# A change to a kernel

A Trainium2 kernel in raw Bass. Each change is traced through the code before it is run; then its result is given, and at the end why.

## The inputs

From the reference program:

~~~python
D_MODEL = 1024
BATCH = 1
SEQ = 256
DEPTH = 2
N_MEM = 256
DN_HEADS = 4
DN_DK = 128
DN_DV = 128
DN_CONV = 4
DN_CHUNK = 64
SWA_HEADS = 8
SWA_KV_HEADS = 2
SWA_DH = 64
WINDOW = 128
XA_HEADS = 4
XA_DH = 128
D_FF = 2816
N_BRANCH = 3
BRANCH_W = 512
DEEPNORM_ALPHA = (2 * DEPTH) ** 0.25
DEEPNORM_BETA = (8 * DEPTH) ** -0.25
LN_EPS = 1e-5
RMS_EPS = 1e-6
NEG_INF = -1e30
IN_SPLITS = (DN_HEADS * DN_DK, DN_HEADS * DN_DK, DN_HEADS * DN_DV, DN_HEADS, DN_HEADS,
             DN_HEADS * DN_DV, SWA_HEADS * SWA_DH, SWA_KV_HEADS * SWA_DH, SWA_KV_HEADS * SWA_DH,
             XA_HEADS * XA_DH, N_BRANCH * D_MODEL)
D_IN = sum(IN_SPLITS)
VALUE_SEGMENTS = (2, 8)
GROUP_WIDTH = D_MODEL // 4
N_GROUPS = 5
MIX_WIDTH = N_GROUPS * GROUP_WIDTH
POOL_WINDOWS = (2, 4, 8, 16)
POOL_CH = GROUP_WIDTH // len(POOL_WINDOWS)
CONV_WIDTH = 31
SHORT_CONV_WIDTH = 3
DIFF_HEADS = 4
DIFF_HEAD_DIM = GROUP_WIDTH // (2 * DIFF_HEADS)
MEM_HEADS = 4
Q_BLOCK = 128
PEER_HEADS = 8
def setup_inputs(seed=0):
    out = dict(first_inputs(seed))
    for name, value in second_inputs(seed + 1).items():
        if name != "x":
            out[name + "_2"] = value
    return out
def setup_inputs(seed=0):
    import zlib
    import numpy as np
    out = dict(_drawn_inputs(seed))
    spreads = {}
    factors = {'mem': 4.434,
     'mem_ln_g': 8.0,
     'mem_ln_b': 8.0,
     'dn_a_log': 2.8,
     'dn_norm_w': 8.0,
     'swa_sinks': 8.0,
     'w_mem_kv': 3.291,
     'conv_ln_g_2': 5.393,
     'conv_ln_b_2': 5.619,
     'diff_qk_norm_2': 5.92,
     'diff_subln_2': 6.026,
     'mem_norm_2': 4.252,
     'mem_qk_norm_2': 4.002,
     'group_norm_2': 2.775,
     'norm_ffn_2': 7.8}
    for name, (base, spread) in spreads.items():
        noise = np.random.default_rng([zlib.crc32(name.encode()), seed]).standard_normal(out[name].shape)
        drawn = base * np.exp(spread * noise) if base else spread * noise
        out[name] = __import__('jax').numpy.asarray(drawn.astype(out[name].dtype))
    for name, factor in factors.items():
        out[name] = (out[name] * factor).astype(out[name].dtype)
    return out
~~~

## The kernel

This version passes the check below. Parts that the changes do not touch are left out, as marked.

~~~python
import math
from contextlib import ExitStack
import numpy as np
import concourse.bass as bass
from concourse import mybir
F32 = mybir.dt.float32
U32 = mybir.dt.uint32
ALU = mybir.AluOpType
ACT = mybir.ActivationFunctionType
AX = mybir.AxisListType
P = 128
D = 1024
KC = D // P
T = 256
TT = T // P
# ... lines 16 to 18 left out
HEADS = 4
CHUNK = 64
SW_HEADS = 8
SW_DH = 64
# ... lines 23 to 26 left out
BLOCKS = 16
SLAB = BLOCKS * P
RING = 3
BANKS = 3
GU_SLABS = FC
# ... lines 32 to 37 stand in the diff
MEM_AT = FFN1_AT + GU_SLABS + DOWN_SLABS
WIN_AT = MEM_AT + MEM_SLABS
BR_AT = WIN_AT + WIN_SLABS
# ... lines 41 to 47 left out
LEVELS = (1, 2, 4, 8, 16, 32)
# ... lines 49 to 61 left out
class Signal:
    def __init__(self, sem, per_layer, before=0):
        self.sem, self.per_layer, self.before = sem, per_layer, before
    def at(self, layer, n):
        return layer * self.per_layer + (self.before + n)
class Steps:
    def __init__(self, eng, sem):
        self.eng, self.sem, self.n = eng, sem, 0
    def did(self, instruction):
        instruction.then_inc(self.sem, 1)
        self.n += 1
    def join(self):
        self.eng.wait_ge(self.sem, self.n)
def signals_of(nc, stack, prefix=""):
    def sem(name):
        return stack.enter_context(nc.semaphore(prefix + name))
    def sig(name, per_layer, before=0):
        return Signal(sem(name), per_layer, before)
    def in_turn(name, *counts):
        one, at, all_ = sem(name), 0, sum(counts)
# ... lines 82 to 87 left out
def first_block(nc, stack, bank, x_tok, x_in, x_rows, stream, wba, params, mem_rows, mem_ln, ln_rows, consts):
    sem, sig, in_turn = signals_of(nc, stack)
    with ExitStack() as ctx:
# ... lines 91 to 94 left out
        ring = sb("ring", RING, BLOCKS, P)
        hid = sb("hid", 24 * T)
        arena = sb("arena", 24 * T)
        ktail = sb("ktail", TT, 2, HEADS, P)
        o_sw = sb("o_sw", HEADS, T)
# ... lines 100 to 109 left out
        gates = hid[:, :].rearrange("p (r t) -> p r t", t=T)
# ... lines 111 to 113 left out
        prob = arena[:, 0:12 * T]
        probT = arena[:, 12 * T:24 * T].rearrange("p (b q) -> p b q", q=P)
# ... lines 116 to 120 left out
        xaq = sb("xaq", HEADS, T)
        swq = sb("swq", HEADS, T)
        kz = sb("kz", 2, T)
        vz = sb("vz", TT, 2, P)
        kmem = sb("kmem", HEADS, T)
        vmem = sb("vmem", TT, HEADS * P)
# ... lines 127 to 132 left out
        X = sb("X", TT, HEADS, P)
        Y = sb("Y", TT, HEADS, P)
        Q = sb("Q", TT, HEADS, P)
        qkT = sb("qkT", TT, HEADS, P)
        kbe = sb("kbe", TT, HEADS, P)
        gb = ktail[:, :, :, :, :].rearrange("p a j h c -> p (a j h c)").rearrange("p (r d) -> p r d", d=D)
        vb = sb("vb", TT, HEADS, P)
        qdec = sb("qdec", TT, HEADS, P)
        o_dn = kT
        o_xa = sb("o_xa", HEADS, T)
        silu_sb = o_sw
        sm = sb("sm", 8, 16)
# ... lines 145 to 147 left out
        u_sb = dec
# ... lines 149 to 151 left out
        def c_(name, n=P):
            return cst[:, CONST_AT[name]:CONST_AT[name] + n]
# ... lines 154 to 159 left out
        slab_done = sig("slab_done", SLABS, RING)
# ... lines 161 to 169 left out
        x_dve = sig("x_dve", 6, 2)
        x_act = sig("x_act", 6, 2)
# ... lines 172 to 178 stand in the diff
        a_shifted, a_plus1 = in_turn("ba_by_dve", 1, 1)
        gU_ready = sig("gU_ready", 1)
# ... lines 181 to 185 left out
        l2_done, tok_done, kk_done, uw_done = in_turn("delta_by_pe", 4, 4, 4, 4)
# ... lines 187 to 191 left out
        xy_ready = sig("xy_ready", 12)
        u_copied = sig("u_copied", 2)
# ... lines 194 to 201 left out
        xa_scores, xa_t, xa_o = in_turn("xa_by_pe", 4, 4, 2)
        xa_max, xa_p = in_turn("xa_by_dve", 4, 1)
        xa_exp, xa_tc, xa_br = in_turn("xa_by_act", 8, 4, 2)
        sw_scores, sw_t, sw_o = in_turn("sw_by_pe", 8, 6, 2)
        sw_masked, sw_max, sw_p = in_turn("sw_by_dve", 8, 1, 2)
        sw_exp, sw_tc, sw_br = in_turn("sw_by_act", 17, 6, 2)
        gate_sig = sig("gate_sig", 8)
        mg_read = sig("mg_read", 24)
        mg_ready = sig("mg_ready", 8)
# ... lines 211 to 218 stand in the diff
                sp.wait_ge(slab_done.sem, n + 1)
                sp.dma_start(ring[:, n % RING].rearrange("p b n -> p (b n)"),
                             stream[n]).then_inc(slab_loaded[n % RING].sem, 16)
            sp.dma_start(x[:, :, :], x_in).then_inc(x_loaded, 16)
            for n in range(RING):
# ... lines 224 to 237 left out
        def tensor(pe, during_last):
            mm = nc.tensor.matmul
            def slab(l, s):
                pe.wait_ge(slab_loaded[s % RING].sem, slab_loaded[s % RING].at(l, 16 * (s // RING + 1)))
                return ring[:, s % RING]
            def two_tiles(out, w, rhs):
                for half in range(2):
                    for k in range(KC):
                        last = mm(out[:, half * T:half * T + T], w[:, half * KC + k, :], rhs[:, k, :],
                                  start=(k == 0), stop=(k == KC - 1))
                return last
# ... lines 249 to 301 left out
            def ffn(l, f, at):
                for j in range(GU_SLABS):
                    w = slab(l, at + j)
                    out = bank[j % BANKS]
                    if j > 0 or (l == 0 and f == 0):
                        pe.wait_ge(hid_ready.sem, hid_ready.at(l, f * FC + j - BANKS + 1))
                        two_tiles(out, w, x).then_inc(slab_done.sem, 1)
# ... lines 309 to 331 left out
            for l in range(DEPTH):
                ffn(l, 0, FFN1_AT)
                for s in range(2):
                    w = slab(l, MEM_AT + s)
                    two_tiles(bank[s], w, mem_n).then_inc(slab_done.sem, 1)
# ... lines 337 to 354 left out
                        last = mm(stat[:, 8 * tt:8 * tt + 8], x[:, k, tt * P:tt * P + P], wba_sb[:, k, :],
                                  start=(k == 0), stop=(k == KC - 1))
# ... lines 357 to 370 stand in the diff
                        for k in range(KC):
                            last = mm(out[:, T + tt * P:T + tt * P + P], x[:, k, tt * P:tt * P + P],
                                      weights[:, KC + k, :], start=(k == 0), stop=(k == KC - 1))
                    last.then_inc(slab_done.sem, 1)
                for w in range(6):
                    project(w)
# ... lines 377 to 414 left out
                for rhs, b in ((kT, 3), (qT, 5)):
                    for tt in range(TT):
                        pe.wait_ge(tok_ready.sem, tok_ready.at(l, b - 3 + tt + 1))
                        for h in range(HEADS):
                            last = mm(bank[b + tt][:, h * P:h * P + P], kT[:, h, tt * P:tt * P + P],
# ... lines 420 to 427 stand in the diff
                            pe.wait_ge(a_ready.sem, a_ready.at(l, 4))
                        else:
                            pe.wait_ge(xy_ready.sem, xy_ready.at(l, 2 * lev))
                        for h in range(HEADS):
# ... lines 432 to 441 stand in the diff
                        for h in range(HEADS):
                            if lev < len(LEVELS) - 1:
                                mm(bank[dx][:, h * P:h * P + P], Y[:, tt, h], Q[:, tt, h], start=True, stop=True)
# ... lines 445 to 463 stand in the diff
                    if n == 0:
                        pe.wait_ge(wT_ready.sem, wT_ready.at(l, 2))
                        pe.wait_ge(u_copied.sem, u_copied.at(l, 2))
# ... lines 467 to 469 left out
                def scan_in(n):
# ... lines 471 to 481 left out
                    if n < 3:
                        for h in range(HEADS):
# ... lines 484 to 559 stand in the diff
                        w4 = slab(l, BR_AT + r // 4)
                    use = r // 2
                    if r % 2 == 0 and use >= BANKS:
                        pe.wait_ge(mg_read.sem, mg_read.at(l, 2 * (use - BANKS) + 2))
                    for k in range(4):
                        last = mm(bank[use % BANKS][:, (r % 2) * T:(r % 2) * T + T], w4[:, 4 * (r % 4) + k, :],
# ... lines 566 to 572 left out
        def scalar(act, step, during_last):
# ... lines 574 to 596 left out
            def ffn(l, f, at):
                for j in range(GU_SLABS):
                    act.wait_ge(slab_done.sem, slab_done.at(l, at + j + 1))
                    fn(silu_sb[:, j % BANKS, :], bank[j % BANKS][:, 0:T], ACT.Silu).then_inc(silu_ready.sem, 1)
# ... lines 601 to 609 left out
                    if j == GB_AT:
                        act.wait_ge(x_tok_ready.sem, x_tok_ready.at(l, 4 * f))
# ... lines 612 to 614 left out
            for l in range(DEPTH):
# ... lines 616 to 620 left out
                for s in range(2):
                    act.wait_ge(slab_done.sem, slab_done.at(l, MEM_AT + s + 1))
                    fn(kmem[:, 2 * s:2 * s + 2, :].rearrange("p h t -> p (h t)"), bank[s][:, :],
                       ACT.Copy).then_inc(mem_evac.sem, 1)
# ... lines 625 to 627 left out
                for mt in range(TT):
                    fn(vmem[:, mt, :], bank[2 if mt == 0 else 0][:, :], ACT.Copy).then_inc(mem_evac.sem, 1)
# ... lines 630 to 632 left out
                fn(tiny[:, 0, :].rearrange("p (t n) -> p t n", t=TT), ba[:, :, 0:HEADS],
                   ACT.Sigmoid).then_inc(beta_ready.sem, 1)
                step.did(fn(tiny[:, 2, :], tiny[:, 1, :], ACT.Abs))
                step.did(fn(tiny[:, 6, 0:HEADS], prm[:, A_LOG:A_LOG + HEADS], ACT.Exp))
                step.join()
                fn(tiny[:, 2, :], tiny[:, 2, :], ACT.Exp, scale=-1.0).then_inc(a_exp.sem, 1)
# ... lines 639 to 648 stand in the diff
                for w in range(6):
                    src = projected(w)
                    if w >= 3:
                        act.wait_ge(conv_done.sem, conv_done.at(l, 2 * (w - 3) + 2))
                    evac_done(fn(pad[:, w % 3, :, CONV_TAPS - 1:], src[:, :].rearrange("p (a t) -> p a t", a=2),
                                 ACT.Copy), w)
# ... lines 655 to 665 left out
                fn(egl[:, :, :], gsm[:, :, 2 * HEADS:4 * HEADS], ACT.Exp).then_inc(g_exps.sem, 1)
                for tt in range(TT):
                    act.wait_ge(dec_diff.sem, dec_diff.at(l, tt + 1))
                    fn(qdec[:, tt].rearrange("p h c -> p (h c)"), bank[3 + tt][:, :],
                       ACT.Exp).then_inc(qdec_exp.sem, 1)
                for tt in range(TT):
                    act.wait_ge(dec_diff.sem, dec_diff.at(l, tt + 1))
                    fn(dec[:, tt], dec[:, tt], ACT.Exp).then_inc(dec_exp.sem, 1)
# ... lines 674 to 688 left out
                for kv in range(2):
                    cols = slice(kv * SW_DH, (kv + 1) * SW_DH)
                    last = fn(vz[:, :, kv, cols],
                              src[:, T:2 * T].rearrange("p (t c) -> p t c", t=TT)[:, :, cols], ACT.Copy)
                    if kv == 0:
# ... lines 694 to 735 stand in the diff
                act.wait_ge(o_copied.sem, o_copied.at(l, 2))
                fn(lt[:, :, :, :].rearrange("p a h c -> p (a h c)"), o_dn[:, :, :].rearrange("p h t -> p (h t)"),
                   ACT.Square).then_inc(o_squared.sem, 1)
                act.wait_ge(sw_max.sem, sw_max.at(l, 1))
                for h in range(SW_HEADS):
                    for qt in range(TT):
                        a, b = (0, P) if qt == 0 else (P, 3 * P)
                        n = SW_HEADS * qt + h
                        part = prob[:, h * 3 * P + a:h * 3 * P + b]
# ... lines 745 to 765 stand in the diff
                    by_channel(l, 1, tt, 1 + 2 * tt, x, *norm_params(l, 1))
                ffn(l, 1, FFN2_AT)
# ... lines 768 to 771 left out
        def vector(dve, step, during_last):
# ... lines 773 to 781 left out
            def residual(l, n, tt, half, end):
                if l == 0 and n == 0:
                    dve.wait_ge(in_loaded, IN_ALL)
                else:
                    dve.wait_ge(x_tok_ready.sem, x_tok_ready.at(l, 2 * n + tt - 1))
# ... lines 787 to 831 left out
            def last_rows(tt):
# ... lines 833 to 837 left out
                v.tensor_tensor(row, row, gb[:, 1, 0:HALF], ALU.add).then_inc(rows_by_dve, 1)
# ... lines 839 to 865 left out
            for l in range(DEPTH):
# ... lines 867 to 906 left out
                    last = v.tensor_tensor(bdiag[:, tt], heads("ident"), row(0, tt), ALU.mult)
# ... lines 908 to 953 left out
                dve.wait_ge(x_tok_ready.sem, x_tok_ready.at(l, 2))
# ... lines 955 to 988 left out
                for tt in range(TT):
                    step.did(v.tensor_tensor(Y[:, tt], heads("ident"), lt[:, tt], ALU.subtract))
                    dve.wait_ge(lq_done.sem, lq_done.at(l, tt + 1))
                    v.tensor_tensor(X[:, tt], heads("ident"), bank[3 + tt][:, :].rearrange("p (h c) -> p h c", h=HEADS),
# ... lines 993 to 999 stand in the diff
                    for tt in range(TT):
                        dx, dy = (5, 6) if tt == 0 else (3, 4)
                        dve.wait_ge(ld_done.sem, ld_done.at(l, 2 * lev - 2 + tt + 1))
                        dve.wait_ge(xy_ready.sem, xy_ready.at(l, 2 * lev))
                        for m, b in ((X, dx), (Y, dy)):
                            if m is X and lev == len(LEVELS) - 1:
                                continue
                            flat = m[:, tt].rearrange("p h c -> p (h c)")
                            last = v.tensor_tensor(flat, flat, bank[b][:, :], ALU.subtract)
# ... lines 1009 to 1014 stand in the diff
                    v.tensor_scalar(wT[:, tt].rearrange("p h c -> p (h c)"), bank[5 + tt][:, :], -1.0, None,
                                    ALU.mult).then_inc(wT_ready.sem, 1)
                def new_values(n):
                    tt, half = n // 2, n % 2
                    dve.wait_ge(ws_done.sem, ws_done.at(l, n + 1))
                    dve.wait_ge(u_copied.sem, u_copied.at(l, tt + 1))
                    rows = slice(half * CHUNK, P)
                    v.tensor_tensor(v_new[rows].rearrange("p h c -> p (h c)"), u_sb[rows, tt].rearrange("p h c -> p (h c)"),
                                    bank[3][rows, :], ALU.add).then_inc(vnew_ready.sem, 1)
                def new_state(n):
# ... lines 1025 to 1027 left out
                    for h in range(HEADS):
                        at = HEADS * half + h
                        last = v.scalar_tensor_tensor(states[(n + 1) % 2][:, h], states[half][:, h], egl[:, tt, at:at + 1], bank[4][:, h * P:h * P + P],
                                                      ALU.mult, ALU.add)
# ... lines 1032 to 1061 stand in the diff
                for qt in range(TT):
                    step.did(v.tensor_reduce(sm[:, 0, SW_HEADS * qt:SW_HEADS * qt + SW_HEADS], parts[qt], AX.X, ALU.max))
                step.join()
                sink = prm[:, SINKS:SINKS + SW_HEADS].unsqueeze(1).broadcast_to([P, TT, SW_HEADS])
# ... lines 1066 to 1077 left out
                for qt in range(TT):
                    r = sm[:, 7, SW_HEADS * qt:SW_HEADS * qt + SW_HEADS].unsqueeze(2).broadcast_to(
                        [P, SW_HEADS, P if qt == 0 else 2 * P])
                    v.tensor_tensor(parts[qt], parts[qt], r, ALU.mult).then_inc(sw_p.sem, 1)
# ... lines 1082 to 1089 left out
                for r in range(3 * KC):
                    j, n = r // 3, r % 3
                    dve.wait_ge(slab_done.sem, slab_done.at(l, BR_AT + r // 4 + 1))
                    dve.wait_ge(gate_sig.sem, gate_sig.at(l, j + 1))
                    half = bank[(r // 2) % BANKS][:, (r % 2) * T:(r % 2) * T + T]
                    dst = merged[:, j, :] if n == 0 else conv[:, j % 2, :]
                    v.tensor_tensor(dst, gates[:, r, :], half, ALU.mult).then_inc(mg_read.sem, 1)
# ... lines 1097 to 1108 left out
        def gpsimd(pool, step):
            g = nc.gpsimd
            for l in range(DEPTH):
                for n in range(3):
                    pool.wait_ge(gb_loaded.sem, gb_loaded.at(l, 16 * (n + 1)))
                    for tt in range(TT):
# ... lines 1115 to 1121 left out
                        g.tensor_tensor(row, row, gb[:, 1, part], ALU.add).then_inc(rows_by_pool if final else x_tok_ready.sem, 1)
# ... lines 1123 to 1136 left out
MIX_BANKS = 2
# ... lines 1138 to 1140 left out
MIX_USES = 12
# ... lines 1142 to 1189 left out
def second_block(nc, stack, bank, x_tok, stream, params, mem_rows, consts, keys, ffn_rows, peer_uv, out, rows_by_dve, rows_by_pool,
                 first_ident):
    sem, sig, in_turn = signals_of(nc, stack, "b_")
    with ExitStack() as ctx:
# ... lines 1194 to 1204 left out
        sm = sb("sm2", 8, 16)
# ... lines 1206 to 1222 left out
        ring = sb("ring2", RING2, BLOCKS, P)
# ... lines 1224 to 1237 left out
        kz = arena[:, 40 * T:48 * T].rearrange("p (n k) -> p n k", k=T)
# ... lines 1239 to 1253 left out
        def c_(name):
            return cst[:, C2_AT[name]:C2_AT[name] + P]
# ... lines 1256 to 1276 left out
        slab_done = sig("slab_done", SLABS2, RING2)
# ... lines 1278 to 1288 left out
        stream_free = [sig(f"stream_free{b}", len(range(b, MIX_USES, MIX_BANKS))) for b in range(MIX_BANKS)]
# ... lines 1290 to 1375 left out
        def tensor(pe):
            mm = nc.tensor.matmul
            tr = nc.tensor.transpose
            def slab(l, s):
                n = l * SLABS2 + s
                pe.wait_ge(slab_loaded[n % RING2], 16 * (n // RING2 + 1))
                return ring[:, n % RING2]
# ... lines 1383 to 1395 left out
            def two_tiles(out_, w, rhs):
                for half in range(2):
                    for k in range(KC):
                        last = mm(out_[:, half * T:half * T + T], w[:, half * KC + k, :], rhs[:, k, :],
                                  start=(k == 0), stop=(k == KC - 1))
                return last
# ... lines 1402 to 1413 left out
            for l in range(DEPTH):
                def project(u):
                    if u >= MIX_BANKS:
                        pe.wait_ge(stream_free[u % MIX_BANKS].sem, stream_free[u % MIX_BANKS].at(l, u // MIX_BANKS))
                    if u == S_DV:
                        project_values(l, u, xn)
                        return
                    src = memg if u == S_MEMK else xn
                    two_tiles(bank[u % MIX_BANKS], slab(l, u), src).then_inc(slab_done.sem, 1)
# ... lines 1423 to 1506 left out
                for h in range(DF_HEADS):
                    for b in range(4):
                        qt, kt = b // 2, b % 2
# ... lines 1510 to 1524 left out
                def outputs(dst, vz, pT):
                    for i in range(GT):
                        for qt in range(TT):
                            terms = [(h, kt) for h in (2 * i, 2 * i + 1) for kt in range(TT)]
# ... lines 1529 to 1547 left out
                for h in range(MA_HEADS):
                    for b in range(4):
                        qt, kt = b // 2, b % 2
# ... lines 1551 to 2181 left out
                    v.tensor_scalar(diag[:, n % DIAGS, :], c_("ident"), dots[:, tt, k:k + 1], soft[:, h % 2, tt, k:k + 1],
                                    ALU.mult, ALU.mult).then_inc(diag_ready.sem, 1)
# ... lines 2184 to 2262 left out
def slab_stream(a):
# ... lines 2264 to 2267 left out
    for l in range(DEPTH):
        for at, name in ((FFN1_AT, "ffn1"), (FFN2_AT, "ffn2")):
# ... lines 2270 to 2273 left out
        kv = np.asarray(a["w_mem_kv"][l])
# ... lines 2275 to 2320 left out
def slab_stream_2(a):
    slabs = np.empty((DEPTH, SLABS2 + 1, P, BLOCKS, P), np.float32)
    def two_tiles(w):
        return tiles_of(w).transpose(1, 0, 2, 3).reshape(P, BLOCKS, P)
    def by_chunk(w):
        return w.reshape(KC, P, GROUP).transpose(1, 0, 2).reshape(P, BLOCKS, P)
    for l in range(DEPTH):
        w = np.asarray(a["w_in_2"][l])
        kv = np.asarray(a["w_mem_kv_2"][l])
        at = {S_POOL: 0, S_CONV: 256, S_GATE: 512, S_DQ: 768, S_DK: 1024, S_H: 1536, S_BG: 1792, S_CG: 2048, S_UM: 2304}
# ... lines 2331 to 2344 left out
        for at, name in ((M_NORM, "norm_mix_2"), (M_MEM, "mem_norm_2"), (M_PSCALE, "pool_scale_2"),
                         (M_CG, "conv_ln_g_2"), (M_CB, "conv_ln_b_2"), (M_GROUP, "group_norm_2")):
            cols = by_partition(a[name][l])
            o[:, at:at + cols.shape[1]] = cols
        for at, name, taps in ((M_DW, "conv_dw_2", TAPS), (M_SW, "sconv_w_2", S_TAPS)):
            o[:, at:at + GT * taps] = np.asarray(a[name][l]).reshape(taps, GT, P).transpose(2, 1, 0).reshape(P, GT * taps)
        for at, g in ((M_DQ, a["diff_qk_norm_2"][l][0]), (M_DK, a["diff_qk_norm_2"][l][1]), (M_SUB, a["diff_subln_2"][l]),
                      (M_MQ, a["mem_qk_norm_2"][l][0]), (M_MK, a["mem_qk_norm_2"][l][1])):
# ... lines 2353 to 2386 left out
        bank = [ctx.enter_context(nc.psum_tensor(f"bank{i}", [P, 512], F32)) for i in range(8)]
# ... lines 2388 to 2430 left out
~~~

## The check

Each version is built for the chip and then run in the instruction-level simulator with its race detector on. The run must end, and the outputs must be finite and agree with the reference within bounds. A version can fail by a data race, a semaphore race, a deadlock, NaN or inf, wrong values, a read of memory that it has not written, or a refusal by the build. The simulator fills memory that was never written with NaN and refuses most reads of bytes that still belong to an earlier tile. The race detector takes semaphore waits and drains, with what follows from them, as order. Queue order serves between TensorE's matmuls and transposes, except in the row-tile case below; on another engine it does not order a compute instruction's write after an earlier compute instruction's read, whatever the distance. It also counts as data races, when nothing orders them, two engines on one PSUM bank and 32-partition quadrant, reads included; two matmuls from different row tiles of one tiling mode into one bank and quadrant; and two Pool instructions in which different Q7 cores both read or both write the same 16 partitions, the cores being counted from each operand's start partition. A wait on an engine's compute instruction covers its earlier compute instructions. Most reads of SBUF or PSUM bytes last written under another tensor's name are refused, padding included.

## Change 1, to the kernel above

~~~diff
--- before.py
+++ after.py
@@ -32,6 +32,9 @@
 DOWN_SLABS = KC * FC // BLOCKS
 MEM_SLABS = 4
 WIN_SLABS = 25
+GATES_FROM = 13
+STREAM_BANK = [w % BANKS for w in range(GATES_FROM)] + [w % 2 for w in range(GATES_FROM, WIN_SLABS)]
+STREAM_USE = [STREAM_BANK[:w].count(STREAM_BANK[w]) for w in range(WIN_SLABS)]
 BR_SLABS = 6
 OUT_SLABS = 4
 FFN1_AT = 0
@@ -172,7 +175,7 @@
         x_tok_ready = sig("x_tok_ready", 6)
         mem_evac = sig("mem_evac", 4)
         ba_done = sig("ba_done", 1)
-        stream_free = [sig(f"stream_free{b}", len(range(b, WIN_SLABS, BANKS))) for b in range(BANKS)]
+        stream_free = [sig(f"stream_free{b}", STREAM_BANK.count(b)) for b in range(BANKS)]
         conv_done = sig("conv_done", 12)
         silu_done = sig("silu_done", 12)
         beta_ready, a_exp, a_ln = in_turn("ba_by_act", 1, 1, 1)
@@ -211,8 +214,7 @@
         zeroed = sem("zeroed")
         rows_by_dve = sem("rows_by_dve")
         rows_by_pool = sem("rows_by_pool")
-        ATT = [0, 1, 2, 6]
-        SWA = [2, 6, 0, 1]
+        ATT = (2, 7)
         def sync(sp, during_last):
             sp.sem_inc(slab_done.sem, RING)
             def fetch(n):
@@ -357,14 +359,14 @@
                 last.then_inc(ba_done.sem, 1)
                 def project(w):
                     weights = slab(l, WIN_AT + w)
+                    out = bank[STREAM_BANK[w]]
                     if w < BANKS:
                         pe.wait_ge(mem_evac.sem, mem_evac.at(l, 4))
                     else:
-                        pe.wait_ge(stream_free[w % BANKS].sem, stream_free[w % BANKS].at(l, w // BANKS))
+                        pe.wait_ge(stream_free[STREAM_BANK[w]].sem, stream_free[STREAM_BANK[w]].at(l, STREAM_USE[w]))
                     if w != 12:
-                        two_tiles(bank[w % BANKS], weights, x).then_inc(slab_done.sem, 1)
+                        two_tiles(out, weights, x).then_inc(slab_done.sem, 1)
                         return
-                    out = bank[w % BANKS]
                     for k in range(KC):
                         mm(out[:, 0:T], weights[:, k, :], x[:, k, :], start=(k == 0), stop=(k == KC - 1))
                     for tt in range(TT):
@@ -420,8 +422,18 @@
                                       rhs[:, h, tt * P:tt * P + P], start=True, stop=True)
                         last.then_inc(kk_done.sem, 1)
                 project(12)
-                w = 13
-                for lev in range(len(LEVELS)):
+                def gate_half(i):
+                    w = GATES_FROM + i // 2
+                    out = bank[STREAM_BANK[w]][:, i % 2 * T:i % 2 * T + T]
+                    if i % 2 == 0:
+                        slab(l, WIN_AT + w)
+                        pe.wait_ge(stream_free[STREAM_BANK[w]].sem, stream_free[STREAM_BANK[w]].at(l, STREAM_USE[w]))
+                    weights = ring[:, (WIN_AT + w) % RING]
+                    for k in range(KC):
+                        last = mm(out, weights[:, i % 2 * KC + k, :], x[:, k, :], start=(k == 0), stop=(k == KC - 1))
+                    if i % 2 == 1:
+                        last.then_inc(slab_done.sem, 1)
+                def level_left(lev):
                     pe.wait_ge(lt_ready.sem, lt_ready.at(l, lev + 1))
                     for tt in range(TT):
                         if lev == 0:
@@ -432,10 +444,7 @@
                             rhs = c_("ident") if lev == 0 else X[:, tt, h]
                             last = mm(bank[3 + tt][:, h * P:h * P + P], lt[:, tt, h], rhs, start=True, stop=True)
                         last.then_inc(lq_done.sem, 1)
-                    project(w)
-                    w += 1
-                    if lev == 0:
-                        continue
+                def level_update(lev):
                     for tt in range(TT):
                         pe.wait_ge(lq_copied.sem, lq_copied.at(l, 2 * lev))
                         dx, dy = (5, 6) if tt == 0 else (3, 4)
@@ -445,19 +454,67 @@
                             last = mm(bank[dy][:, h * P:h * P + P], Q[:, tt, h], Y[:, tt, h],
                                       start=True, stop=True)
                         last.then_inc(ld_done.sem, 1)
-                    project(w)
-                    w += 1
-                pe.wait_ge(xy_ready.sem, xy_ready.at(l, 12))
-                for tt in range(TT):
-                    for h in range(HEADS):
-                        last = mm(bank[3 + tt][:, h * P:h * P + P], Y[:, tt, h], vb[:, tt, h], start=True, stop=True)
-                    last.then_inc(uw_done.sem, 1)
-                for tt in range(TT):
-                    for h in range(HEADS):
-                        last = mm(bank[5 + tt][:, h * P:h * P + P], kbe[:, tt, h], Y[:, tt, h], start=True, stop=True)
-                    last.then_inc(uw_done.sem, 1)
-                project(w)
-                assert w == WIN_SLABS - 1
+                def xa_scores_of(h):
+                    if h == 0:
+                        pe.wait_ge(stream_free[2].sem, stream_free[2].at(l, STREAM_BANK.count(2)))
+                    if h >= 2:
+                        pe.wait_ge(xa_exp.sem, xa_exp.at(l, 2 * (h - 1)))
+                    for qt in range(TT):
+                        last = mm(bank[ATT[h % 2]][:, qt * T:qt * T + T], xaq[:, h, qt * P:qt * P + P],
+                                  kmem[:, h, :], start=True, stop=True)
+                    last.then_inc(xa_scores.sem, 1)
+                def xa_transposes(h):
+                    if h < 2:
+                        pe.wait_ge(xa_p.sem, xa_p.at(l, 1))
+                    else:
+                        pe.wait_ge(xa_tc.sem, xa_tc.at(l, h - 1))
+                    for b in range(4):
+                        qt, mt = b // 2, b % 2
+                        last = nc.tensor.transpose(bank[ATT[h % 2]][:, b * P:b * P + P],
+                                                   prob[:, (2 * h + qt) * T + mt * P:(2 * h + qt) * T + mt * P + P],
+                                                   c_("ident"))
+                    last.then_inc(xa_t.sem, 1)
+                def xa_output(pair):
+                    pe.wait_ge(xa_tc.sem, xa_tc.at(l, 4))
+                    for h in (2 * pair, 2 * pair + 1):
+                        for qt in range(TT):
+                            at = (h % 2) * T + qt * P
+                            for mt in range(TT):
+                                last = mm(bank[ATT[pair]][:, at:at + P], vmem[:, mt, h * P:h * P + P],
+                                          probT[:, 4 * h + 2 * qt + mt, :], start=(mt == 0), stop=(mt == 1))
+                    last.then_inc(xa_o.sem, 1)
+                def sw_scores_of(h):
+                    i, kv = h % 4, h // 4
+                    if h < 2:
+                        pe.wait_ge(xa_br.sem, xa_br.at(l, h + 1))
+                    else:
+                        pe.wait_ge(sw_masked.sem, sw_masked.at(l, h - 1))
+                    out = bank[ATT[h % 2]]
+                    mm(out[:, 0:P], swq[:, i, 0:P], kz[:, kv, 0:P], start=True, stop=True)
+                    mm(out[:, P:3 * P], swq[:, i, P:2 * P], kz[:, kv, :], start=True,
+                       stop=True).then_inc(sw_scores.sem, 1)
+                def sw_transposes(grp):
+                    if grp < 2:
+                        pe.wait_ge(sw_p.sem, sw_p.at(l, 2))
+                    else:
+                        pe.wait_ge(sw_tc.sem, sw_tc.at(l, grp - 1))
+                    for b in range(4):
+                        n = 4 * grp + b
+                        last = nc.tensor.transpose(bank[ATT[grp % 2]][:, b * P:b * P + P],
+                                                   prob[:, n * P:n * P + P], c_("ident"))
+                    last.then_inc(sw_t.sem, 1)
+                def sw_output(pair):
+                    pe.wait_ge(sw_tc.sem, sw_tc.at(l, 6))
+                    for i in (2 * pair, 2 * pair + 1):
+                        out = bank[ATT[pair]]
+                        for qt in range(TT):
+                            at = (i % 2) * T + qt * P
+                            terms = [(kv, kt, 3 * (i + 4 * kv) + (0 if qt == 0 else 1 + kt))
+                                     for kv in range(2) for kt in range(qt + 1)]
+                            for n, (kv, kt, b) in enumerate(terms):
+                                last = mm(out[:, at:at + P], vz[:, kt, kv, :], probT[:, b, :],
+                                          start=(n == 0), stop=(n == len(terms) - 1))
+                    last.then_inc(sw_o.sem, 1)
                 def scan_out(n):
                     tt = n // 2
                     pe.wait_ge(s_ready.sem, s_ready.at(l, n + 1))
@@ -484,76 +541,92 @@
                             last = mm(bank[4][:, h * P:h * P + P], ktail[:, tt, half, h], v_new[:, h],
                                       start=True, stop=True)
                         last.then_inc(s_done.sem, 1)
-                for b in range(BANKS):
-                    uses = stream_free[b].per_layer
-                    pe.wait_ge(stream_free[b].sem, stream_free[b].at(l, uses))
+                level_left(0)
+                xa_scores_of(0)
+                xa_scores_of(1)
+                gate_half(0)
+                level_left(1)
+                gate_half(1)
+                level_update(1)
+                xa_scores_of(2)
+                xa_scores_of(3)
+                gate_half(2)
+                level_left(2)
+                gate_half(3)
+                level_update(2)
+                gate_half(4)
+                level_left(3)
+                gate_half(5)
+                level_update(3)
+                xa_transposes(0)
+                xa_transposes(1)
+                gate_half(6)
+                level_left(4)
+                gate_half(7)
+                level_update(4)
+                xa_transposes(2)
+                xa_transposes(3)
+                gate_half(8)
+                level_left(5)
+                xa_output(0)
+                gate_half(9)
+                level_update(5)
+                xa_output(1)
+                gate_half(10)
+                pe.wait_ge(xy_ready.sem, xy_ready.at(l, 12))
+                for tt in range(TT):
+                    for h in range(HEADS):
+                        last = mm(bank[3 + tt][:, h * P:h * P + P], Y[:, tt, h], vb[:, tt, h], start=True, stop=True)
+                    last.then_inc(uw_done.sem, 1)
+                for tt in range(TT):
+                    for h in range(HEADS):
+                        last = mm(bank[5 + tt][:, h * P:h * P + P], kbe[:, tt, h], Y[:, tt, h], start=True, stop=True)
+                    last.then_inc(uw_done.sem, 1)
+                sw_scores_of(0)
+                sw_scores_of(1)
+                gate_half(11)
                 scan_out(0)
-                for h in range(HEADS):
-                    for qt in range(TT):
-                        last = mm(bank[ATT[h]][:, qt * T:qt * T + T], xaq[:, h, qt * P:qt * P + P],
-                                  kmem[:, h, :], start=True, stop=True)
-                    last.then_inc(xa_scores.sem, 1)
+                gate_half(12)
                 scan_in(0)
+                sw_scores_of(2)
+                sw_scores_of(3)
                 scan_out(1)
-                pe.wait_ge(xa_p.sem, xa_p.at(l, 1))
-                for h in range(HEADS):
-                    for b in range(4):
-                        qt, mt = b // 2, b % 2
-                        last = nc.tensor.transpose(bank[ATT[h]][:, b * P:b * P + P],
-                                                   prob[:, (2 * h + qt) * T + mt * P:(2 * h + qt) * T + mt * P + P],
-                                                   c_("ident"))
-                    last.then_inc(xa_t.sem, 1)
+                gate_half(13)
                 scan_in(1)
+                sw_scores_of(4)
+                sw_scores_of(5)
                 scan_out(2)
-                for pair in range(2):
-                    pe.wait_ge(xa_tc.sem, xa_tc.at(l, 4))
-                    for h in (2 * pair, 2 * pair + 1):
-                        for qt in range(TT):
-                            at = (h % 2) * T + qt * P
-                            for mt in range(TT):
-                                last = mm(bank[pair][:, at:at + P], vmem[:, mt, h * P:h * P + P],
-                                          probT[:, 4 * h + 2 * qt + mt, :], start=(mt == 0), stop=(mt == 1))
-                    last.then_inc(xa_o.sem, 1)
+                gate_half(14)
                 scan_in(2)
+                sw_scores_of(6)
+                sw_scores_of(7)
                 scan_out(3)
-                for h in range(SW_HEADS):
-                    i, kv = h % 4, h // 4
-                    if h < 4:
-                        pe.wait_ge(xa_br.sem, xa_br.at(l, 2))
-                    else:
-                        pe.wait_ge(sw_masked.sem, sw_masked.at(l, h - 4 + 1))
-                    out = bank[SWA[h % 4]]
-                    mm(out[:, 0:P], swq[:, i, 0:P], kz[:, kv, 0:P], start=True, stop=True)
-                    mm(out[:, P:3 * P], swq[:, i, P:2 * P], kz[:, kv, :], start=True,
-                       stop=True).then_inc(sw_scores.sem, 1)
+                gate_half(15)
                 scan_in(3)
+                gate_half(16)
                 pe.wait_ge(o_squared.sem, o_squared.at(l, 1))
                 for i in range(2):
                     mm(bank[3 + i][:, :], c_("mean_dv"), lt[:, i].rearrange("p h c -> p (h c)"),
                        start=True, stop=True).then_inc(o_ms.sem, 1)
-                pe.wait_ge(sw_p.sem, sw_p.at(l, 2))
-                for grp in range(6):
-                    if grp >= 4:
-                        pe.wait_ge(sw_tc.sem, sw_tc.at(l, grp - 4 + 1))
-                    for b in range(4):
-                        n = 4 * grp + b
-                        last = nc.tensor.transpose(bank[SWA[grp % 4]][:, b * P:b * P + P],
-                                                   prob[:, n * P:n * P + P], c_("ident"))
-                    last.then_inc(sw_t.sem, 1)
-                pe.wait_ge(sw_tc.sem, sw_tc.at(l, 6))
-                for i in range(4):
-                    out = bank[i // 2]
-                    for qt in range(TT):
-                        at = (i % 2) * T + qt * P
-                        terms = [(kv, kt, 3 * (i + 4 * kv) + (0 if qt == 0 else 1 + kt))
-                                 for kv in range(2) for kt in range(qt + 1)]
-                        for n, (kv, kt, b) in enumerate(terms):
-                            last = mm(out[:, at:at + P], vz[:, kt, kv, :], probT[:, b, :],
-                                      start=(n == 0), stop=(n == len(terms) - 1))
-                    if i % 2 == 1:
-                        last.then_inc(sw_o.sem, 1)
+                gate_half(17)
+                gate_half(18)
+                gate_half(19)
+                sw_transposes(0)
+                sw_transposes(1)
+                gate_half(20)
+                sw_transposes(2)
+                sw_transposes(3)
+                gate_half(21)
+                sw_transposes(4)
+                sw_transposes(5)
+                gate_half(22)
+                sw_output(0)
+                sw_output(1)
+                gate_half(23)
                 pe.wait_ge(o_ready.sem, o_ready.at(l, 1))
                 pe.wait_ge(sw_br.sem, sw_br.at(l, 2))
+                for b in range(2):
+                    pe.wait_ge(stream_free[b].sem, stream_free[b].at(l, STREAM_BANK.count(b)))
                 branch = (o_dn, o_sw, o_xa)
                 for r in range(3 * KC):
                     if r % 4 == 0:
@@ -639,10 +712,10 @@
                 act.wait_ge(a_plus1.sem, a_plus1.at(l, 1))
                 fn(tiny[:, 4, :], tiny[:, 3, :], ACT.Ln).then_inc(a_ln.sem, 1)
                 def evac_done(instruction, w):
-                    instruction.then_inc(stream_free[w % BANKS].sem, 1)
+                    instruction.then_inc(stream_free[STREAM_BANK[w]].sem, 1)
                 def projected(w):
                     act.wait_ge(slab_done.sem, slab_done.at(l, WIN_AT + w + 1))
-                    return bank[w % BANKS]
+                    return bank[STREAM_BANK[w]]
                 def silu_tile(t):
                     act.wait_ge(conv_done.sem, conv_done.at(l, t + 1))
                     fn((kT, qT, vT)[t // 4][:, t % 4, :], conv[:, t % 2, :], ACT.Silu).then_inc(silu_done.sem, 1)
@@ -694,42 +767,72 @@
                         step.did(last)
                 evac_done(last, 12)
                 def gate_raw(w):
-                    r = 2 * (w - 13)
+                    r = 2 * (w - GATES_FROM)
                     evac_done(fn(gates[:, r:r + 2, :].rearrange("p r t -> p (r t)"), projected(w)[:, :], ACT.Copy), w)
-                gate_raw(13)
-                for lev in range(1, len(LEVELS)):
+                def copy_left(lev):
                     for tt in range(TT):
                         act.wait_ge(lq_done.sem, lq_done.at(l, 2 * lev + tt + 1))
                         fn(Q[:, tt].rearrange("p h c -> p (h c)"), bank[3 + tt][:, :],
                            ACT.Copy).then_inc(lq_copied.sem, 1)
-                    gate_raw(12 + 2 * lev)
-                    gate_raw(13 + 2 * lev)
-                for tt in range(TT):
-                    act.wait_ge(uw_done.sem, uw_done.at(l, tt + 1))
-                    fn(u_sb[:, tt].rearrange("p h c -> p (h c)"), bank[3 + tt][:, :],
-                       ACT.Copy).then_inc(u_copied.sem, 1)
-                gate_raw(24)
-                act.wait_ge(x_tok_ready.sem, x_tok_ready.at(l, 2))
-                for h in range(HEADS):
+                def xa_exps(h):
                     act.wait_ge(xa_max.sem, xa_max.at(l, h + 1))
                     for qt in range(TT):
                         n = 2 * h + qt
-                        fn(prob[:, n * T:n * T + T], bank[ATT[h]][:, qt * T:qt * T + T], ACT.Exp,
+                        fn(prob[:, n * T:n * T + T], bank[ATT[h % 2]][:, qt * T:qt * T + T], ACT.Exp,
                            bias=sm[:, 1, n:n + 1], scale=P ** -0.5,
                            accum_out=sm[:, 2, n:n + 1]).then_inc(xa_exp.sem, 1)
-                for h in range(HEADS):
+                def xa_copy(h):
                     act.wait_ge(xa_t.sem, xa_t.at(l, h + 1))
-                    fn(probT[:, 4 * h:4 * h + 4, :].rearrange("p b q -> p (b q)"), bank[ATT[h]][:, :],
+                    fn(probT[:, 4 * h:4 * h + 4, :].rearrange("p b q -> p (b q)"), bank[ATT[h % 2]][:, :],
                        ACT.Copy).then_inc(xa_tc.sem, 1)
+                def xa_branch(pair):
+                    act.wait_ge(xa_o.sem, xa_o.at(l, pair + 1))
+                    fn(o_xa[:, 2 * pair:2 * pair + 2, :].rearrange("p h t -> p (h t)"), bank[ATT[pair]][:, :],
+                       ACT.Copy).then_inc(xa_br.sem, 1)
                 def copy_o(tt):
                     act.wait_ge(o_done.sem, o_done.at(l, tt + 1))
                     fn(o_dn[:, :, tt * P:tt * P + P], bank[5][:, :].rearrange("p (h c) -> p h c", h=HEADS),
                        ACT.Copy).then_inc(o_copied.sem, 1)
+                def sw_copy(grp):
+                    act.wait_ge(sw_t.sem, sw_t.at(l, grp + 1))
+                    fn(probT[:, 4 * grp:4 * grp + 4, :].rearrange("p b q -> p (b q)"), bank[ATT[grp % 2]][:, :],
+                       ACT.Copy).then_inc(sw_tc.sem, 1)
+                def sw_branch(pair):
+                    act.wait_ge(sw_o.sem, sw_o.at(l, pair + 1))
+                    fn(o_sw[:, 2 * pair:2 * pair + 2, :].rearrange("p h t -> p (h t)"), bank[ATT[pair]][:, :],
+                       ACT.Copy).then_inc(sw_br.sem, 1)
+                def gate_sigmoid(j):
+                    fn(gates[:, 3 * j:3 * j + 3, :], gates[:, 3 * j:3 * j + 3, :],
+                       ACT.Sigmoid).then_inc(gate_sig.sem, 1)
+                act.wait_ge(x_tok_ready.sem, x_tok_ready.at(l, 2))
+                xa_exps(0)
+                xa_exps(1)
+                copy_left(1)
+                gate_raw(13)
+                xa_exps(2)
+                xa_exps(3)
+                copy_left(2)
+                gate_raw(14)
+                copy_left(3)
+                gate_raw(15)
+                xa_copy(0)
+                xa_copy(1)
+                copy_left(4)
+                gate_raw(16)
+                xa_copy(2)
+                xa_copy(3)
+                copy_left(5)
+                xa_branch(0)
+                gate_raw(17)
+                xa_branch(1)
+                for tt in range(TT):
+                    act.wait_ge(uw_done.sem, uw_done.at(l, tt + 1))
+                    fn(u_sb[:, tt].rearrange("p h c -> p (h c)"), bank[3 + tt][:, :],
+                       ACT.Copy).then_inc(u_copied.sem, 1)
+                gate_raw(18)
+                gate_raw(19)
                 copy_o(0)
-                for pair in range(2):
-                    act.wait_ge(xa_o.sem, xa_o.at(l, pair + 1))
-                    fn(o_xa[:, 2 * pair:2 * pair + 2, :].rearrange("p h t -> p (h t)"), bank[pair][:, :],
-                       ACT.Copy).then_inc(xa_br.sem, 1)
+                gate_raw(20)
                 copy_o(1)
                 act.wait_ge(s_done.sem, s_done.at(l, 3))
                 rows_of_gain(l, 1)
@@ -745,21 +848,30 @@
                         fn(part, part, ACT.Exp, bias=sm[:, 1, n:n + 1],
                            accum_out=sm[:, 2, n:n + 1]).then_inc(sw_exp.sem, 1)
                 fn(sm[:, 5, :], sm[:, 4, :], ACT.Exp).then_inc(sw_exp.sem, 1)
+                gate_raw(21)
                 for i in range(2):
                     act.wait_ge(o_ms.sem, o_ms.at(l, i + 1))
                     fn(Y[:, i].rearrange("p h c -> p (h c)"), bank[3 + i][:, :], ACT.Sqrt,
                        bias=eps[:, 1:2]).then_inc(o_std.sem, 1)
-                for grp in range(6):
-                    act.wait_ge(sw_t.sem, sw_t.at(l, grp + 1))
-                    fn(probT[:, 4 * grp:4 * grp + 4, :].rearrange("p b q -> p (b q)"), bank[SWA[grp % 4]][:, :],
-                       ACT.Copy).then_inc(sw_tc.sem, 1)
-                for j in range(KC):
-                    fn(gates[:, 3 * j:3 * j + 3, :], gates[:, 3 * j:3 * j + 3, :],
-                       ACT.Sigmoid).then_inc(gate_sig.sem, 1)
-                for pair in range(2):
-                    act.wait_ge(sw_o.sem, sw_o.at(l, pair + 1))
-                    fn(o_sw[:, 2 * pair:2 * pair + 2, :].rearrange("p h t -> p (h t)"), bank[pair][:, :],
-                       ACT.Copy).then_inc(sw_br.sem, 1)
+                gate_raw(22)
+                sw_copy(0)
+                sw_copy(1)
+                gate_sigmoid(0)
+                gate_sigmoid(1)
+                sw_copy(2)
+                sw_copy(3)
+                gate_sigmoid(2)
+                gate_sigmoid(3)
+                gate_raw(23)
+                sw_copy(4)
+                sw_copy(5)
+                gate_sigmoid(4)
+                gate_sigmoid(5)
+                sw_branch(0)
+                sw_branch(1)
+                gate_sigmoid(6)
+                gate_raw(24)
+                gate_sigmoid(7)
                 root_table()
                 for tt in range(TT):
                     scaled(l, 1, tt)
@@ -993,7 +1105,7 @@
                                     ALU.subtract).then_inc(xy_ready.sem, 1)
                 step.join()
                 level_part(1)
-                for lev in range(1, len(LEVELS)):
+                def level_step(lev):
                     if lev < len(LEVELS) - 1:
                         dve.wait_ge(lq_done.sem, lq_done.at(l, 2 * lev + 2))
                         level_part(lev + 1)
@@ -1009,6 +1121,27 @@
                             if m is X:
                                 step.did(last)
                         last.then_inc(xy_ready.sem, 1)
+                def xa_max_of(h):
+                    dve.wait_ge(xa_scores.sem, xa_scores.at(l, h + 1))
+                    step.did(v.tensor_reduce(sm[:, 0, 2 * h:2 * h + 2], bank[ATT[h % 2]][:, :].rearrange("p (q k) -> p q k", q=TT),
+                                             AX.X, ALU.max))
+                    step.join()
+                    v.tensor_scalar(sm[:, 1, 2 * h:2 * h + 2], sm[:, 0, 2 * h:2 * h + 2], -P ** -0.5, None,
+                                    ALU.mult).then_inc(xa_max.sem, 1)
+                xa_max_of(0)
+                xa_max_of(1)
+                level_step(1)
+                xa_max_of(2)
+                xa_max_of(3)
+                level_step(2)
+                dve.wait_ge(xa_exp.sem, xa_exp.at(l, 8))
+                step.did(v.reciprocal(sm[:, 3, 0:8], sm[:, 2, 0:8]))
+                step.join()
+                p8 = prob[:, 0:8 * T].rearrange("p (n k) -> p n k", k=T)
+                v.tensor_tensor(p8, p8, sm[:, 3, 0:8].unsqueeze(2).broadcast_to([P, 8, T]), ALU.mult).then_inc(xa_p.sem, 1)
+                level_step(3)
+                level_step(4)
+                level_step(5)
                 v.memset(states[0], 0.0).then_inc(s_ready.sem, 1)
                 for tt in range(TT):
                     dve.wait_ge(uw_done.sem, uw_done.at(l, 3 + tt))
@@ -1032,30 +1165,27 @@
                         if h < HEADS - 1:
                             step.did(last)
                     last.then_inc(s_ready.sem, 1)
+                def sw_mask(h):
+                    if h == 0:
+                        dve.wait_ge(xa_t.sem, xa_t.at(l, 4))
+                    dve.wait_ge(sw_scores.sem, sw_scores.at(l, h + 1))
+                    v.scalar_tensor_tensor(prob[:, h * 3 * P:(h + 1) * 3 * P], bank[ATT[h % 2]][:, 0:3 * P], SW_DH ** -0.5,
+                                           c_("sw_first", 3 * P), ALU.mult, ALU.add).then_inc(sw_masked.sem, 1)
+                sw_mask(0)
+                sw_mask(1)
                 new_values(0)
-                for h in range(HEADS):
-                    dve.wait_ge(xa_scores.sem, xa_scores.at(l, h + 1))
-                    step.did(v.tensor_reduce(sm[:, 0, 2 * h:2 * h + 2], bank[ATT[h]][:, :].rearrange("p (q k) -> p q k", q=TT),
-                                             AX.X, ALU.max))
-                    step.join()
-                    v.tensor_scalar(sm[:, 1, 2 * h:2 * h + 2], sm[:, 0, 2 * h:2 * h + 2], -P ** -0.5, None,
-                                    ALU.mult).then_inc(xa_max.sem, 1)
                 new_state(0)
+                sw_mask(2)
+                sw_mask(3)
                 new_values(1)
-                dve.wait_ge(xa_exp.sem, xa_exp.at(l, 8))
-                step.did(v.reciprocal(sm[:, 3, 0:8], sm[:, 2, 0:8]))
-                step.join()
-                p8 = prob[:, 0:8 * T].rearrange("p (n k) -> p n k", k=T)
-                v.tensor_tensor(p8, p8, sm[:, 3, 0:8].unsqueeze(2).broadcast_to([P, 8, T]), ALU.mult).then_inc(xa_p.sem, 1)
                 new_state(1)
+                sw_mask(4)
+                sw_mask(5)
                 new_values(2)
                 new_state(2)
+                sw_mask(6)
+                sw_mask(7)
                 new_values(3)
-                dve.wait_ge(xa_t.sem, xa_t.at(l, 4))
-                for h in range(SW_HEADS):
-                    dve.wait_ge(sw_scores.sem, sw_scores.at(l, h + 1))
-                    v.scalar_tensor_tensor(prob[:, h * 3 * P:(h + 1) * 3 * P], bank[SWA[h % 4]][:, 0:3 * P], SW_DH ** -0.5,
-                                           c_("sw_first", 3 * P), ALU.mult, ALU.add).then_inc(sw_masked.sem, 1)
                 dve.wait_ge(sw_masked.sem, sw_masked.at(l, SW_HEADS))
                 s3 = prob[:, 0:SW_HEADS * 3 * P].rearrange("p (h k) -> p h k", k=3 * P)
                 parts = [s3[:, :, 0:P], s3[:, :, P:3 * P]]
~~~

### Trace

1. Hunks in order.
- Constants: `GATES_FROM`, `STREAM_BANK`, `STREAM_USE`. Slabs 0-12 go to banks w%3, gate slabs 13-24 to banks w%2.
- `stream_free` counts now follow `STREAM_BANK.count(b)`.
- `ATT = (2, 7)` replaces ATT/SWA, so attention uses banks 2 and 7.
- `project` takes its bank and wait from the tables.
- PE: the gate projections are cut into 24 `gate_half` calls. The levels, cross attention and window attention become functions, called with the scan in a new order.
- ACT: `evac_done`/`projected` use the table. `copy_left`, `xa_*`, `gate_raw`, `sw_copy` and `gate_sigmoid` are interleaved.
- DVE: `level_step`, `xa_max_of` and the `xa_p` multiply move into the levels. `sw_mask` moves into the scan.

2. Tables. Bank 0 has slabs 0,3,6,9,12 (5), then 14,16,...,24 (6): 11. Bank 1 has 1,4,7,10 (4), then 13,15,...,23 (6): 10. Bank 2 has 4. The total is 25. `STREAM_USE[13]`=4, so bank 1 waits for slab 10. `STREAM_USE[14]`=5 means slab 12, `STREAM_USE[15]`=5 means slab 13, and `STREAM_USE[24]`=10 means slab 22. Each equals the uses before it, so the waits name the right evacuation. For w<13 they equal the old w//3.

3. Slabs. `gate_half(i)` calls `slab` for even i and increments `slab_done` for odd i: i=1 finishes slab 13, i=11 slab 18, i=23 slab 24. That is twelve increments in stream order. The second half has `start=(k == 0)` in a bank where half 0 is already complete. The Trainium skill's PSUM page says `first_mm` clears bits and not data, so half 0 survives.

4. Do the `in_turn` groups still count in order? PE: xa_scores 4, xa_t 4, xa_o 2, in that order. DVE: four xa_max, then xa_p. ACT: 8 exps, 4 copies, 2 branches. Window: 8 scores, 6 transposes, 2 outputs; 8 masks, then max, then p; 17 exps, 6 copies, 2 branches. No value is met by the wrong increment.

5. Banks 2 and 7. `xa_scores_of(0)` waits stream_free[2] at 4, which is slab 11. Scores h=2 wait xa_exp at 2 and h=3 at 4, each after both exps on the bank; the DVE max precedes those exps. Transposes 0,1 wait `xa_p`, which follows xa_exp 8. Transposes 2,3 wait xa_tc 1,2. Outputs wait xa_tc 4. Window scores 0,1 wait xa_br 1,2, and h waits sw_masked h-1: h=2 gives 1, h=7 gives 6. Transposes wait sw_p 2, then sw_tc grp-1, and outputs wait sw_tc 6. All reuse is ordered. Whether bank 7 carries `stat`/`gsm` is left out. Any reader of it that comes before a_ready 4 or lt_ready 1 is behind `level_left(0)`, but the unseen lines cannot settle more.

6. Can the new order deadlock in the levels? DVE xa_max 0,1 needs scores 0,1, issued after `level_left(0)`. ACT exps 0,1 follow, then `copy_left(1)` needs lq_done 3,4. PE reaches `level_left(1)` once lt_ready 2 and xy_ready 2 stand, both before xa_max on DVE. `level_update(1)` waits lq_copied 2. `level_step(1)` then gives xy_ready 4, and xa_max 2,3 and exps 2,3 precede `copy_left(2)`. In the middle, `gate_half(6)` wants stream_free[0] at 6, given by `gate_raw(14)`, which ACT runs before `copy_left(3)`. At level 5, lq_copied 10 needs xa_copy 0-3 and `gate_raw(16)`, whose slab closed at `gate_half(7)`. No cycle is found.

7. Scan and tail. `scan_out(0)` wants u_copied 2, issued before `gate_raw(18)`. `gate_raw(19)` needs `gate_half(13)`, which precedes `scan_in(1)`, so `copy_o(0)` can be reached. `gate_half(16)` wants bank 1 at 8 (4 plus 13,15,17,19), met by `gate_raw(19)`. `gate_half(20)` wants bank 1 at 9, met by `gate_raw(21)`, whose slab closed at `gate_half(17)`. `gate_half(22)` wants bank 0 at 10, met by `gate_raw(22)` after the two square roots, and those need only o_ms. The last merge waits, 11 and 10, come after `gate_half(23)`. This part runs to its end on the printed lines.

8. `prob`. `x_tok_ready` at 2 still precedes the first ACT write. `sw_mask(0)` waits xa_t 4 before overwriting what the transposes read. `probT` is rewritten by `sw_copy(0)` only after sw_t 1, which is later on PE than both xa outputs. The remaining arena aliases are in left-out lines.

9. Scalar-only chains. The old code had every gate copy far ahead of the sigmoids, with ACT waits on PE in between. Now `gate_raw(w)` writes rows 2(w-13) and the next, while `gate_sigmoid(j)` reads and writes rows 3j..3j+2. Which copies have come back to ACT through a semaphore?
- j=0,1: rows 0-5, slabs 13-15. PE waited stream_free for these before `sw_transposes(0)`, and ACT waits its sw_t. Closed.
- j=2,3: rows 6-11, slabs 16-18, closed the same way.
- j=4,5: rows 12-17, slabs 19-21. `gate_half(20)` waits for slab 21's copy, and ACT then waits sw_t 5,6. Closed.
- j=6: rows 18-20, slabs 22 and 23. `gate_raw(23)` precedes `sw_copy(5)`. `sw_output(0)` waits sw_tc 6, and `sw_branch(0)` waits sw_o 1. Closed.

10. j=7: rows 21-23. The printed order is `gate_sigmoid(6)`, `gate_raw(24)`, `gate_sigmoid(7)`. `gate_raw(24)` has r=22 and writes rows 22 and 23. It first waits slab_done for slab 24, an event before this write, and afterwards only increments stream_free[0]. `gate_sigmoid(7)` is `fn(gates[:, 3 * j:3 * j + 3, :], ...)` with no wait at all; it reads rows 21-23 and overwrites them. PE's wait on stream_free[0] at 11 is on another engine, and nothing returns from it to ACT before the sigmoid.

11. Does ACT's strict queue close this? The skill's VectorE page reports stale same-engine reads without a semaphore, and the same for a ScalarE accumulator output used as the next op's scale. The checker counts waits and drains as order, with queue order serving only TensorE. The kernel itself places `step.join()` between Abs and Exp on `tiny`. `fn` cannot hide a join, since its result is passed to `step.did` with the join written separately. The read after write, and the write after write, on rows 22-23 stay open.

12. DVE neighbours, briefly: `xa_max_of` joins between the reduce and the scale, the reciprocal joins before `p8`, and `level_step` has its xy_ready wait. The merge on DVE waits gate_sig 8 for the last channel, which does not order the two ACT instructions with each other.

13. Weighing. Semaphore counts, bank reuse and progress hold on the printed lines. The pair `gate_raw(24)` then `gate_sigmoid(7)` has no ordering on any schedule and occurs in layer 0 already. The forecast is a reported data race on `gates` rows 22-23 in SBUF.

Verdict before the run: it fails with a data race (chance of passing: 5 in 100).

### Result

The version failed with a data race.

~~~text
RaceCondition: Single-core race (core 0)
READ(hid) without proper synchronization with prior op WRITE(hid) which is Activation instruction #172, but this READ is only synchronized with Activation instructions through #166.
Prior Instruction I-8382 : ACT Activation wait:S[slab_done]>=65 out=[dt.float32@hid_set+5632:[[6144, 128], [1, 512]]] in=[dt.float32@bank0_set:[[512, 128], [1, 512]], 0, 1, 0] func=ActivationFunctionType.Copy  update:S[stream_free0]++1
Current Instruction I-8383 : ACT Activation out=[dt.float32@hid_set+5376:[[6144, 128], [1, 768]]] in=[dt.float32@hid_set+5376:[[6144, 128], [1, 768]], 0, 1, 0] func=ActivationFunctionType.Sigmoid  update:S[gate_sig]++1
~~~

## Why change 1 failed

Another version passed the same check. Against the failing version:

~~~diff
--- before.py
+++ after.py
@@ -802,6 +802,8 @@
                     fn(o_sw[:, 2 * pair:2 * pair + 2, :].rearrange("p h t -> p (h t)"), bank[ATT[pair]][:, :],
                        ACT.Copy).then_inc(sw_br.sem, 1)
                 def gate_sigmoid(j):
+                    w = GATES_FROM + (3 * j + 2) // 2
+                    act.wait_ge(stream_free[STREAM_BANK[w]].sem, stream_free[STREAM_BANK[w]].at(l, STREAM_USE[w] + 1))
                     fn(gates[:, 3 * j:3 * j + 3, :], gates[:, 3 * j:3 * j + 3, :],
                        ACT.Sigmoid).then_inc(gate_sig.sem, 1)
                 act.wait_ge(x_tok_ready.sem, x_tok_ready.at(l, 2))
~~~

In the last channel ACT runs `gate_raw(24)` and then `gate_sigmoid(7)`. The copy has r = 2·(24−13) = 22 and writes rows 22-23. At 256 floats a row this is offset 5632, length 512, as in I-8382. The sigmoid reads and rewrites rows 21-23, offset 5376, length 768, as in I-8383. I-8382's wait on `slab_done` comes before its write, and I-8383 has no wait, so ACT is known complete only through #166 while the write is #172.

The deciding rule comes from the check as described and the message: queue order on ACT does not order a read after a write; a wait or drain must.

In the passing kernel `gate_raw(24)` stood early. PE waited for all of `stream_free` before `scan_out(0)`, and ACT's later waits on PE, such as `sw_t`, carried that back.

The repair gives w = 13 + 23//2 = 24, bank 0, and a wait at 10+1 = 11. That is exactly the increment of `gate_raw(24)`, so it cures the hazard. Chip harm is unclear and not run: the Trainium skill's VectorE page reports stale same-engine reads, on ScalarE only for an accumulator output used as `scale`. This read reaches row 22 only after 256 elements.

The trace in hindsight. The forecast was right. Steps 9 and 10 decided it: the sigmoids for j=0 to 6 are covered by waits that return to ACT, and j=7 is not. The message confirms step 13's pair and layer 0: with 22 + 11 + 4 slabs before the window of 25 (22 being D_FF/128), `slab_done` for slab 24 is 3 + 37 + 25 = 65. The repaired version's pass settles the doubts on left-out lines in steps 5 (bank 7) and 8 (arena aliases), and the progress claims of steps 6 and 7, for the simulator only.

To carry over. When copies and an in-place activation on the same engine are interleaved anew, find for each tile, the last above all, a wait or an explicit drain that covers the copy's completion before the activation reads those rows.
